# Overlapping the layer boundary and start-up, and reordering the mixer's schedule of projections, attention and top-k rounds

A Trainium2 kernel in raw Bass, reviewed for correctness before it was run.

## The reference

~~~python
import jax, jax.numpy as jnp
from jax import lax
import numpy as np
D_MODEL = 1024
BATCH = 1
SEQ = 1024
DEPTH = 2
PE_DIM = 256
HEAD_DIM = 64
ROPE_THETA = 10000.0
ATT_WIDTH = 3 * D_MODEL // 8
ATT_HEADS = ATT_WIDTH // HEAD_DIM
Q_RANK = D_MODEL // 4
IDX_HEADS = 8
IDX_DIM = 64
TOPK_MAX = 256
Q_BLOCK = 128
RWKV_WIDTH = 3 * D_MODEL // 8
RWKV_HEADS = RWKV_WIDTH // HEAD_DIM
DECAY_RANK = 64
ICLR_RANK = 64
GATE_RANK = 128
GN_EPS = 64e-5
POOL_WINDOWS = (2, 4, 8, 16)
POOL_WIDTH = D_MODEL - ATT_WIDTH - RWKV_WIDTH
POOL_GROUP = POOL_WIDTH // len(POOL_WINDOWS)
A_SIZES = (Q_RANK, HEAD_DIM, HEAD_DIM, IDX_DIM, IDX_HEADS)
B_SIZES = (RWKV_WIDTH, RWKV_WIDTH, RWKV_WIDTH, DECAY_RANK, ICLR_RANK, GATE_RANK)
A_COLS = sum(A_SIZES)
B_COLS = sum(B_SIZES)
N_IN = A_COLS + B_COLS + POOL_WIDTH
MIX_WIDTH = ATT_WIDTH + RWKV_WIDTH + POOL_WIDTH
D_FF = 4 * D_MODEL
ALPHA = (2 * DEPTH) ** 0.25
BETA = (8 * DEPTH) ** -0.25
LN_EPS = 1e-5
RMS_EPS = 1e-6
kernel_name = 'hymba_dsa_rwkv7_pool_deepnorm'
def _split(z, sizes):
    offs = np.cumsum(sizes)[:-1].tolist()
    return jnp.split(z, offs, axis=-1)
def layer_norm(x, g, b):
    xf = x.astype(jnp.float32)
    mu = xf.mean(-1, keepdims=True)
    var = jnp.square(xf - mu).mean(-1, keepdims=True)
    return ((xf - mu) * lax.rsqrt(var + LN_EPS) * g + b).astype(x.dtype)
def rms_norm(x, g):
    xf = x.astype(jnp.float32)
    return (xf * lax.rsqrt(jnp.square(xf).mean(-1, keepdims=True) + RMS_EPS) * g).astype(x.dtype)
def rotary_tables(positions):
    inv_freq = ROPE_THETA ** (-jnp.arange(0, HEAD_DIM, 2, dtype=jnp.float32) / HEAD_DIM)
    ang = positions.astype(jnp.float32)[..., None] * inv_freq
    return jnp.cos(ang)[:, :, None, :], jnp.sin(ang)[:, :, None, :]
def rotary(x, cos, sin):
    x1, x2 = jnp.split(x.astype(jnp.float32), 2, axis=-1)
    return jnp.concatenate([x1 * cos - x2 * sin, x2 * cos + x1 * sin], axis=-1).astype(x.dtype)
def token_shift(z):
    return jnp.pad(z, ((0, 0), (1, 0), (0, 0)))[:, :-1]
def dsa_sparse_attention(q, iq, iw, k, v, ik):
    B, S = q.shape[0], q.shape[1]
    topk = min(TOPK_MAX, S // 4)
    nblk = S // Q_BLOCK
    key_pos = jnp.arange(S)
    gather = jax.vmap(lambda a, i: a[i])
    def to_blocks(a):
        return jnp.moveaxis(a.reshape((B, nblk, Q_BLOCK) + a.shape[2:]), 1, 0)
    def block(args):
        qb, iqb, iwb, tb = args
        logits = jnp.einsum('bqhd,bsd->bqhs', iqb, ik, preferred_element_type=jnp.float32) * IDX_DIM ** -0.5
        score = jnp.einsum('bqhs,bqh->bqs', jax.nn.relu(logits), iwb.astype(jnp.float32))
        causal = key_pos[None, :] <= tb[:, None]
        score = jnp.where(causal[None], score, -jnp.inf)
        _, sel = lax.top_k(score, topk)
        k_sel = gather(k, sel)
        v_sel = gather(v, sel)
        s = jnp.einsum('bqhd,bqkd->bqhk', qb, k_sel, preferred_element_type=jnp.float32) * HEAD_DIM ** -0.5
        valid = sel <= tb[None, :, None]
        s = jnp.where(valid[:, :, None, :], s, -jnp.inf)
        pr = jax.nn.softmax(s, axis=-1)
        return jnp.einsum('bqhk,bqkd->bqhd', pr.astype(v.dtype), v_sel)
    t_blocks = jnp.arange(S).reshape(nblk, Q_BLOCK)
    out = lax.map(block, (to_blocks(q), to_blocks(iq), to_blocks(iw), t_blocks))
    return jnp.moveaxis(out, 0, 1).reshape(B, S, -1)
def rwkv7_time_mix(zb, mu, w0, w2, a0, a2, g2, k_k, k_a, r_k, lnx_g, lnx_b):
    f32 = jnp.float32
    B, S = zb.shape[0], zb.shape[1]
    zb = zb + (token_shift(zb) - zb) * mu
    r, k, v, wl, al, gl = _split(zb, B_SIZES)
    w = -jax.nn.softplus(-(w0 + jnp.tanh(wl) @ w2)) - 0.5
    decay = jnp.exp(-jnp.exp(w.astype(f32)))
    a = jax.nn.sigmoid(a0 + al @ a2)
    g = jax.nn.sigmoid(gl) @ g2
    heads = lambda t: t.astype(f32).reshape(B, S, RWKV_HEADS, HEAD_DIM)
    kk = heads(k * k_k)
    kk = kk / jnp.maximum(jnp.sqrt(jnp.sum(kk * kk, -1, keepdims=True)), 1e-12)
    k = k * (1.0 + (a - 1.0) * k_a)
    r_h, k_h, v_h, a_h, w_h = heads(r), heads(k), heads(v), heads(a), heads(decay)
    xs = tuple(jnp.moveaxis(t, 1, 0) for t in (r_h, w_h, k_h, v_h, -kk, kk * a_h))
    def step(state, inp):
        r_t, w_t, k_t, v_t, a_t, b_t = inp
        sa = jnp.einsum('bhij,bhj->bhi', state, a_t)
        state = state * w_t[:, :, None, :] + sa[..., None] * b_t[:, :, None, :] + v_t[..., None] * k_t[:, :, None, :]
        return state, jnp.einsum('bhij,bhj->bhi', state, r_t)
    s0 = jnp.zeros((B, RWKV_HEADS, HEAD_DIM, HEAD_DIM), f32)
    _, y = lax.scan(step, s0, xs)
    y = jnp.moveaxis(y, 0, 1)
    ym = y.mean(-1, keepdims=True)
    yv = jnp.square(y - ym).mean(-1, keepdims=True)
    yn = ((y - ym) * lax.rsqrt(yv + GN_EPS)).reshape(B, S, RWKV_WIDTH) * lnx_g + lnx_b
    bonus = (jnp.sum(r_h * k_h * r_k, -1, keepdims=True) * v_h).reshape(B, S, RWKV_WIDTH)
    return ((yn + bonus) * g).astype(zb.dtype)
def multiscale_pool(zc, pool_w, pool_scale):
    B, S = zc.shape[0], zc.shape[1]
    zf = zc.astype(jnp.float32).reshape(B, S, len(POOL_WINDOWS), POOL_GROUP)
    cs = jnp.pad(jnp.cumsum(zf, axis=1), ((0, 0), (1, 0), (0, 0), (0, 0)))
    t = jnp.arange(S)
    outs = []
    for gi, win in enumerate(POOL_WINDOWS):
        c = cs[:, :, gi]
        lagged = jnp.pad(c, ((0, 0), (win, 0), (0, 0)))[:, :S + 1]
        wsum = c[:, 1:] - lagged[:, 1:]
        count = jnp.minimum(t + 1, win).astype(jnp.float32)[None, :, None]
        outs.append(wsum / count - zf[:, :, gi])
    pooled = jnp.stack(outs, axis=2).astype(zc.dtype)
    mixed = jnp.einsum('bsgc,gcd->bsgd', pooled, pool_w)
    return mixed.reshape(B, S, POOL_WIDTH) * pool_scale
def hybrid_mixer(x, cos, sin, w_in, w_uq, w_uqi, attn_norm_g, rwkv_mu, rwkv_w0, rwkv_w2, rwkv_a0,
                 rwkv_a2, rwkv_g2, rwkv_k_k, rwkv_k_a, rwkv_r_k, rwkv_lnx_g, rwkv_lnx_b, pool_w,
                 pool_scale, w_out):
    B, S = x.shape[0], x.shape[1]
    z = x @ w_in
    za, zb, zc = _split(z, (A_COLS, B_COLS, POOL_WIDTH))
    cq, ka, va, ik, iw = _split(za, A_SIZES)
    q = rotary((cq @ w_uq).reshape(B, S, ATT_HEADS, HEAD_DIM), cos, sin)
    iq = rotary((cq @ w_uqi).reshape(B, S, IDX_HEADS, IDX_DIM), cos, sin)
    ka = rotary(ka[:, :, None, :], cos, sin)[:, :, 0]
    ik = rotary(ik[:, :, None, :], cos, sin)[:, :, 0]
    o_a = dsa_sparse_attention(q, iq, iw * IDX_HEADS ** -0.5, ka, va, ik)
    o_a = rms_norm(o_a, attn_norm_g)
    o_b = rwkv7_time_mix(zb, rwkv_mu, rwkv_w0, rwkv_w2, rwkv_a0, rwkv_a2, rwkv_g2, rwkv_k_k,
                         rwkv_k_a, rwkv_r_k, rwkv_lnx_g, rwkv_lnx_b)
    o_c = multiscale_pool(zc, pool_w, pool_scale)
    return jnp.concatenate([o_a, o_b, o_c], axis=-1) @ w_out
def setup_inputs(seed: int = 0) -> dict:
    key = jax.random.key(seed)
    keys = jax.random.split(key, 40)
    ctr = [0]
    f32 = jnp.float32
    def nk():
        ctr[0] += 1
        return keys[ctr[0] - 1]
    def nrm(shape, scale):
        return jax.random.normal(nk(), shape, f32) * scale
    def gain(shape):
        return 1.0 + nrm(shape, 0.02)
    def unif(shape, lo, hi):
        return jax.random.uniform(nk(), shape, f32, lo, hi)
    L = DEPTH
    return {
        'x': nrm((BATCH, SEQ, D_MODEL), 1.0),
        'p': nrm((DEPTH, BATCH, SEQ, PE_DIM), 1.0),
        'positions': jnp.tile(jnp.arange(SEQ, dtype=jnp.int32)[None, :], (BATCH, 1)),
        'ln_emb_g': gain((D_MODEL,)),
        'ln_emb_b': nrm((D_MODEL,), 0.01),
        'w_in': nrm((L, D_MODEL, N_IN), D_MODEL ** -0.5),
        'w_uq': nrm((L, Q_RANK, ATT_WIDTH), Q_RANK ** -0.5),
        'w_uqi': nrm((L, Q_RANK, IDX_HEADS * IDX_DIM), Q_RANK ** -0.5),
        'attn_norm_g': gain((L, ATT_WIDTH)),
        'rwkv_mu': unif((L, B_COLS), 0.0, 1.0),
        'rwkv_w0': unif((L, RWKV_WIDTH), -6.0, -1.0),
        'rwkv_w2': nrm((L, DECAY_RANK, RWKV_WIDTH), 0.5 * DECAY_RANK ** -0.5),
        'rwkv_a0': nrm((L, RWKV_WIDTH), 0.1),
        'rwkv_a2': nrm((L, ICLR_RANK, RWKV_WIDTH), ICLR_RANK ** -0.5),
        'rwkv_g2': nrm((L, GATE_RANK, RWKV_WIDTH), GATE_RANK ** -0.5),
        'rwkv_k_k': 0.85 + nrm((L, RWKV_WIDTH), 0.02),
        'rwkv_k_a': gain((L, RWKV_WIDTH)),
        'rwkv_r_k': nrm((L, RWKV_HEADS, HEAD_DIM), 0.1),
        'rwkv_lnx_g': gain((L, RWKV_WIDTH)),
        'rwkv_lnx_b': nrm((L, RWKV_WIDTH), 0.01),
        'pool_w': nrm((L, len(POOL_WINDOWS), POOL_GROUP, POOL_GROUP), POOL_GROUP ** -0.5),
        'pool_scale': gain((L, POOL_WIDTH)),
        'w_out': nrm((L, MIX_WIDTH, D_MODEL), BETA * MIX_WIDTH ** -0.5),
        'ln1_g': gain((L, D_MODEL)),
        'ln1_b': nrm((L, D_MODEL), 0.01),
        'mlp_w1': nrm((L, D_MODEL, D_FF), D_MODEL ** -0.5),
        'mlp_w2': nrm((L, D_FF, D_MODEL), BETA * D_FF ** -0.5),
        'pe_proj': nrm((L, PE_DIM, D_MODEL), BETA * PE_DIM ** -0.5),
        'pe_gate': nrm((L, D_MODEL, D_MODEL), D_MODEL ** -0.5),
        'pe_gate_b': nrm((L, D_MODEL), 0.01),
        'ln2_g': gain((L, D_MODEL)),
        'ln2_b': nrm((L, D_MODEL), 0.01),
    }
def reference(x, p, positions, ln_emb_g, ln_emb_b, w_in, w_uq, w_uqi, attn_norm_g, rwkv_mu, rwkv_w0,
              rwkv_w2, rwkv_a0, rwkv_a2, rwkv_g2, rwkv_k_k, rwkv_k_a, rwkv_r_k, rwkv_lnx_g, rwkv_lnx_b,
              pool_w, pool_scale, w_out, ln1_g, ln1_b, mlp_w1, mlp_w2, pe_proj, pe_gate, pe_gate_b,
              ln2_g, ln2_b):
    cos, sin = rotary_tables(positions)
    x = layer_norm(x, ln_emb_g, ln_emb_b)
    for i in range(DEPTH):
        mix = hybrid_mixer(x, cos, sin, w_in[i], w_uq[i], w_uqi[i], attn_norm_g[i], rwkv_mu[i],
                           rwkv_w0[i], rwkv_w2[i], rwkv_a0[i], rwkv_a2[i], rwkv_g2[i], rwkv_k_k[i],
                           rwkv_k_a[i], rwkv_r_k[i], rwkv_lnx_g[i], rwkv_lnx_b[i], pool_w[i],
                           pool_scale[i], w_out[i])
        x = layer_norm(ALPHA * x + mix, ln1_g[i], ln1_b[i])
        ffn = jnp.square(jax.nn.relu(x @ mlp_w1[i])) @ mlp_w2[i]
        ple = jax.nn.sigmoid(x @ pe_gate[i] + pe_gate_b[i]) * (p[i] @ pe_proj[i])
        x = layer_norm(ALPHA * x + ffn + ple, ln2_g[i], ln2_b[i])
    return x
_drawn_inputs = setup_inputs
def setup_inputs(seed=0):
    import zlib
    import numpy as np
    out = dict(_drawn_inputs(seed))
    spreads = {}
    factors = {'attn_norm_g': 7.072,
     'rwkv_w2': 8.0,
     'rwkv_a0': 7.19,
     'rwkv_k_k': 31.314,
     'rwkv_k_a': 8.0,
     'rwkv_lnx_g': 22.499,
     'rwkv_lnx_b': 29.995,
     'pool_scale': 8.0,
     'ln1_b': 3.047,
     'pe_gate_b': 26.742,
     'ln2_b': 2.952}
    for name, (base, spread) in spreads.items():
        noise = np.random.default_rng([zlib.crc32(name.encode()), seed]).standard_normal(out[name].shape)
        drawn = base * np.exp(spread * noise) if base else spread * noise
        out[name] = __import__('jax').numpy.asarray(drawn.astype(out[name].dtype))
    for name, factor in factors.items():
        out[name] = (out[name] * factor).astype(out[name].dtype)
    return out
~~~

## The kernel before

This version passed the check below.

Parts that the change does not touch are left out, as marked.

~~~python
from contextlib import ExitStack
import numpy as np
import concourse.bass as bass
from concourse import mybir
F32 = mybir.dt.float32
F32R = mybir.dt.float32r
I32 = mybir.dt.int32
ALU = mybir.AluOpType
ACT = mybir.ActivationFunctionType
ds = bass.ds
P = 128
DM = 1024
S = 1024
DEPTH = 2
KT = DM // P
HALF = 512
NB = S // P
HD = 64
NH = 6
NP = NH // 2
IH = 8
TOPK = 256
FIRST_TOPK = TOPK // P
CH = 64
LEVELS = 5
DFF = 4096
FB = 8
FT = DFF // FB // P
ALPHA = (2 * DEPTH) ** 0.25
LN_EPS = 1e-5
RMS_EPS = 1e-6
GN_EPS = 64e-5
DECAY = float(np.exp(-0.5))
BIG = -1e30
TWO_PI = 2 * np.pi
# ... lines 36 to 38 left out
MAGIC = 1.5 * 2 ** 23
PI_SAFE = 3.1415925
ZW = 18
KIK, KIKSW, CQ0, CQ1, VAIW, PZ0, PZ1, WA, GL = range(9)
R0, K0, V0 = 9, 12, 15
BR, BK, BV, BW, BG = 0, 3, 6, 9, 10
B_OF = {WA: BW, GL: BG, **{R0 + i: BR + i for i in range(3)}, **{K0 + i: BK + i for i in range(3)},
        **{V0 + i: BV + i for i in range(3)}}
PCOL = {}
_n = 0
for _name, _w in (("mu", 11), ("w0", 3), ("a0", 3), ("kk", 3), ("ka", 3), ("rk", 3), ("lg", 3), ("lb", 3),
                  ("ag", 3), ("ps", 2), ("l1g", 8), ("l1b", 8), ("gb", 8), ("l2g", 8), ("l2b", 8)):
    PCOL[_name] = _n
    _n += _w
NPAR = _n
CC = {}
_n = 0
for _name, _w in (("ident", P), ("block", P), ("mean", P), ("causal", P), ("invf", 1), ("sgn", 1),
                  ("invc", 32), ("invw", 2)):
    CC[_name] = _n
# ... lines 59 to 61 left out
RING = 4
GAP = 2
N_F = 2 * FT
N_WOUT, N_GATE, N_MLP = KT, KT + GAP, FB * N_F
W_LAYER = ZW + N_WOUT + N_GATE + N_MLP
MLP0 = ZW + N_WOUT + N_GATE
GAP_SLOTS = [(MLP0 - 1 - i) % RING for i in range(GAP)]
assert W_LAYER % RING == 0 and MLP0 % RING == 0 and N_F % RING == 0 and 2 * FT == KT
ATTENTION = [("s", 0), ("s", 1), ("lg", 2), ("lg", 3), ("pt", 0), ("pt", 1), ("pv", 0), ("s", 2), ("pv", 1), ("s", 3),
             ("lg", 4), ("lg", 5), ("pt", 2), ("pt", 3), ("pv", 2), ("s", 4), ("pv", 3), ("s", 5), ("lg", 6), ("lg", 7),
             ("pt", 4), ("pt", 5), ("pv", 4), ("pv", 5), ("fin", 0)]
ROUNDS = TOPK // 8
Z_HALVES = {2: 2, 3: 3, 4: 4, 5: 4, 6: 6, 7: 6}
def attention_items(b, lg=None):
    items = [("lg", lg, 0), ("lg", lg, 1)] if lg else []
    return items + [(what, lg if what == "lg" else b, h) for what, h in ATTENTION if what != "lg" or lg]
def spread_in(items, extra):
    out, k = [], 0
    for i, item in enumerate(items):
        while k < len(extra) and (2 * k + 1) * len(items) <= 2 * i * len(extra):
            out.append(extra[k])
            k += 1
        out.append(item)
    return out + extra[k:]
def mix_plan():
    z = [("z", i, hf) for i in range(ZW) for hf in range(2)]
    first = FIRST_TOPK
    plan = z[:8] + [("iq", first, 0), ("q", 0, 0)] + z[8:10] + [("vt", 0, 0)]
    plan += [("lg", first, h) for h in range(IH)] + [("iq", first + 1, 0)]
    at, shifted = 10, 5
    for b in range(first, NB):
        items = []
        if b == first:
            items += attention_items(0) + [("q", 1, 0)]
        items += attention_items(b - 1, b + 1 if b + 1 < NB else None)
        if b + 2 < NB:
            items.append(("iq", b + 2, 0))
        items.append(("q", b, 0))
        items = spread_in(items, z[at:at + Z_HALVES[b]])
        at += Z_HALVES[b]
        plan += spread_in(items, [("round", b, i) for i in range(ROUNDS)])
        plan.append(("bias", b, 0))
        plan += [("shift", i, 0) for i in range(shifted, at // 2)]
        shifted = at // 2
    plan += z[at:] + attention_items(NB - 1) + [("shift", i, 0) for i in range(shifted, ZW)] + [("rms", 0, 0)]
    return plan
class Bank:
    def __init__(self, full, free, uses, silent=()):
        self.full, self.free = full, free
        self.n = len(uses)
        self.at = {u: i for i, u in enumerate(uses)}
        loud = [u for u in uses if u not in silent]
        self.n_full = len(loud)
        self.at_full = {u: i for i, u in enumerate(loud)}
        assert len(self.at) == self.n
    def before(self, turn, use):
        return turn * self.n + (self.at[use] + 1)
    def written(self, turn, use):
        return turn * self.n_full + (self.at_full[use] + 1)
    def read(self, turn, use):
        return turn * self.n + (self.at[use] + 2)
def trunk(nc, xT, pT, pos, w_in, w_uq, w_lr, w_pool, w_out, w_gate, w_pe, w_1, w_2, par, emb, con1, con2, out):
    cs_dram = nc.dram_tensor("cs_scratch", (2, P, S), F32, kind="Internal").ap()
    with ExitStack() as ctx:
        def sb(name, shape, scope=ctx, dt=F32):
            return scope.enter_context(nc.sbuf_tensor(name, shape, dt))
        def sem(name):
            return ctx.enter_context(nc.semaphore(name))
        C1 = sb("C1", [P, NC1])
        PAR = sb("PAR", [P, NPAR])
        EMB = sb("EMB", [P, 2 * KT])
        WR = sb("WR", [P, RING, KT, P])
        def cc(name, w=P):
            return C1[:, CC[name]:CC[name] + w]
        def par_col(name, i):
            return PAR[:, PCOL[name] + i:PCOL[name] + i + 1]
        ident, block_ones, mean_ones, causal = cc("ident"), cc("block"), cc("mean"), cc("causal")
        ff = ExitStack()
        XH = sb("XH", [P, KT, S], ff, F32R)
        XL = sb("XL", [P, KT, S], ff, F32R)
        HH = sb("HH", [P, FT, S], ff, F32R)
        HL = sb("HL", [P, FT, S], ff, F32R)
# ... lines 144 to 146 left out
        MH = sb("MH", [P, KT, S], ff, F32R)
        ff.close()
        X = sb("X", [P, KT, S])
        A3 = sb("A3", [P, 3, S])
        PZ = sb("PZ", [P, 2, S])
        BZ = sb("BZ", [P, 11, S])
        KA2 = A3[:, 2, :]
        m = ExitStack()
        CT = sb("CT", [P, S], m)
        ST = sb("ST", [P, S], m)
        IK2 = sb("IK2", [P, S], m)
        VT = sb("VT", [P, NB, 72], m)
        IW = sb("IW", [P, NB, IH], m)
        UQ = sb("UQ", [P, 14, 2, P], m)
        SC = sb("SC", [P, 2, S], m)
        WK = sb("WK", [P, 2, S], m)
        R = sb("R", [P, 2, S], m)
        PB = sb("PB", [P, 2, S], m)
        PT = sb("PT", [P, 2, NB, P], m)
        QT = sb("QT", [P, 3, P], m)
        IQ = sb("IQ", [P, 4, P], m)
        T2 = sb("T2", [P, 4, P], m)
        OT = sb("OT", [P, NB, NH, HD], m)
        NM = sb("NM", [P, NB, NH], m)
        MX = sb("MX", [P, NB, NH], m)
        SM = sb("SM", [P, NB, NH], m)
        SI = sb("SI", [P, NB, NH], m)
        M8 = sb("M8", [P, 8], m)
        SS = sb("SS", [P, NB], m)
        SD = sb("SD", [P, NB], m)
        SHT = sb("SHT", [P, HALF], m)
        m.close()
        m = ExitStack()
        KK = sb("KK", [P, 3, S], m)
        KA = sb("KA", [P, 3, S], m)
        LP = sb("LP", [P, 3, S], m)
        LG = sb("LG", [P, 3, P], m)
# ... lines 184 to 186 left out
        LWA = sb("LWA", [P, 2, 3, P], pre)
        PW = sb("PW", [P, 2, P], pre)
        T1 = sb("T1", [P, S], pre)
        T3 = sb("T3", [P, S], pre)
        RSM = sb("RSM", [P, S], pre)
        PA = sb("PA", [P, S], pre)
        PC = sb("PC", [P, S], pre)
# ... lines 194 to 196 left out
        PX = sb("PX", [P, 3, 2, CH + 1], loop)
        PI = sb("PI", [P, 3, P], loop)
        AR = sb("AR", [P, 3, 2, P], loop)
        BT = sb("BT", [P, 3, P], loop)
        KTL = sb("KTL", [P, 3, P], loop)
        BH = sb("BH", [P, 3, P], loop)
        KH = sb("KH", [P, 3, P], loop)
        RHS = sb("RHS", [P, NH, P], loop)
        VTOK = sb("VTOK", [P, NH, HD], loop)
        BTOK = sb("BTOK", [P, NH, HD], loop)
        KTOK = sb("KTOK", [P, NH, HD], loop)
        AM = sb("AM", [P, NH, 4, P], loop)
        BM = sb("BM", [P, 2, NH, P], loop)
        TI = sb("TI", [P, NH, P], loop)
        TT = sb("TT", [P, NH, P], loop)
        XS = sb("XS", [P, NH, P], loop)
        WU = XS
        VS = BZ[:, BW, 0:3 * P].rearrange("p (a b) -> p a b", a=3)
        NS = BZ[:, BW, 3 * P:6 * P].rearrange("p (c a b) -> p c a b", c=2, a=3)
        GT = AM[:, 0:3, 2, :]
        MT = AM[:, 3:6, 2, :]
# ... lines 218 to 226 left out
        Y = sb("Y", [P, KT, S], m)
        WH = sb("WH", [P, 2, KT, P], m, F32R)
        WL = sb("WL", [P, 2, KT, P], m, F32R)
        SQ = sb("SQ", [P, 2, HALF], m)
        STD = sb("STD", [P, 2, HALF], m)
        RST = sb("RST", [P, 2, HALF], m)
        out_only = ExitStack()
        ML = sb("ML", [P, KT, S], out_only, F32R)
        out_only.close()
        PE_IN = sb("PE_IN", [P, 2, S], m)
        PEW = sb("PEW", [P, KT, 2, P], m)
        RB = sb("RB", [P, 4, HALF], m)
        m.close()
        banks = [ctx.enter_context(nc.psum_tensor(f"bank{i}", [P, HALF], F32)) for i in range(4)]
        wide1 = ctx.enter_context(nc.psum_tensor("wide1", [P, 2 * HALF], F32))
        wide2 = ctx.enter_context(nc.psum_tensor("wide2", [P, 2 * HALF], F32))
        BK_ = [banks[0][:, :], banks[1][:, :], banks[2][:, :], banks[3][:, :], wide1[:, 0:HALF], wide1[:, HALF:],
               wide2[:, 0:HALF], wide2[:, HALF:]]
        WIDE = [wide1, wide2]
        NARROW = [BK_[2], BK_[3]]
# ... lines 247 to 254 left out
        MEETS = 4
        def met_value(L, n):
            return L * (4 * MEETS) + 4 * (n + 2)
        cos_ready, cs_ready = sem("cos_ready"), sem("cs_ready")
# ... lines 259 to 277 left out
        NTOP = NB - FIRST_TOPK
# ... lines 279 to 303 left out
        N_TILDE = 6
# ... lines 305 to 308 left out
        N_DENSE = FT + KT
        D_USES = (N_WOUT + KT + FB * N_DENSE) // 2
# ... lines 311 to 318 left out
        N_SPLIT = N_WOUT + KT + FB * N_F
        def split_seq(i):
            return i - ZW - (GAP if i >= MLP0 else 0)
        def last_tile(i):
            if i < MLP0:
                return i - ZW
            j = i - MLP0
            return N_WOUT + KT + (j if j < FT else FT + 2 * (j - FT) + 1)
        mixed = [A3[:, i, :] for i in range(3)] + [BZ[:, BR + i, :] for i in range(3)] + [PZ[:, i, :] for i in range(2)]
        block = ctx.enter_context(nc.Block())
        def hs(hf):
            return slice(hf * HALF, (hf + 1) * HALF)
        def meet(e, L, n):
            e.drain().then_inc(met, 1)
            e.wait_ge(met, met_value(L, n))
            settle(e)
        def settle(e):
# ... lines 336 to 339 left out
            return 16 * (i // RING + 1 - (i >= MLP0 and i % RING in GAP_SLOTS))
        def spread(ap, n):
            return ap.unsqueeze(1).broadcast_to([ap.shape[0], n, ap.shape[1]])
        @block.sync
        def _(e):
            e.dma_start(C1[:, :], con1).then_inc(con_landed, 16)
            e.dma_start(EMB[:, :], emb).then_inc(con_landed, 16)
            e.dma_start(BZ[:, 0, :].bitcast(I32), pos.broadcast_to([P, S])).then_inc(pos_landed, 16)
            e.dma_start(Y[:, :, :], xT).then_inc(x_landed, 16)
            e.wait_ge(cos_ready, 1)
            e.dma_start(cs_dram[0], BZ[:, 4, :]).then_inc(cs_stored, 16)
            e.dma_start(cs_dram[1], BZ[:, 5, :]).then_inc(cs_stored, 16)
            e.wait_ge(cs_stored, 32)
            def weight_block(L, i):
                e.wait_ge(w_used, L * W_LAYER + (i + 1))
                if i < ZW:
                    src = w_in[ds(L, 1), i]
                elif i < ZW + N_WOUT:
                    src = w_out[ds(L, 1), i - ZW]
                else:
                    src = w_gate[ds(L, 1), i - ZW - N_WOUT]
                e.dma_start(WR[:, i % RING, :, :], src[0]).then_inc(w_landed[i % RING], 16)
            with e.Fori(0, DEPTH) as L:
                for i in range(RING):
                    weight_block(L, i)
                e.wait_ge(met, met_value(L, -1))
                e.dma_start(PAR[:, :], par[ds(L, 1)][0]).then_inc(par_landed, 16)
                e.dma_start(CT[:, :], cs_dram[0]).then_inc(layer_landed, 16)
                e.dma_start(ST[:, :], cs_dram[1]).then_inc(layer_landed, 16)
                e.dma_start(UQ[:, :, :, :], w_uq[ds(L, 1)][0]).then_inc(layer_landed, 16)
                weight_block(L, 4)
                weight_block(L, 5)
                e.wait_ge(kik_done, L + 1)
                e.dma_start(A3[HD:P, 2, :], A3[0:HD, 2, :]).then_inc(dup_landed, 16)
                e.dma_start(IK2[0:HD, :], IK2[HD:P, :]).then_inc(dup_landed, 16)
                for i in range(6, ZW + RING):
                    weight_block(L, i)
                e.wait_ge(met, met_value(L, 0))
                e.dma_start(C2[:, :], con2).then_inc(rwkv_landed, 16)
                e.dma_start(LG[:, :, :], w_lr[ds(L, 1)][0, :, 2]).then_inc(rwkv_landed, 16)
                e.dma_start(LWA[:, :, :, :], w_lr[ds(L, 1)][0, :, 0:2]).then_inc(rwkv_landed, 16)
                e.dma_start(PW[:, :, :], w_pool[ds(L, 1)][0]).then_inc(rwkv_landed, 16)
                e.wait_ge(met, met_value(L, 2))
                settle(e)
                for i in range(ZW + RING, MLP0 - GAP):
# ... lines 385 to 390 left out
                with e.Fori(0, FB) as f:
                    for i in range(N_F):
                        e.wait_ge(w_used, L * W_LAYER + f * N_F + (MLP0 + i + 1))
                        src = w_1 if i < FT else w_2
                        e.dma_start(WR[:, i % RING, :, :], src[ds(L * FB + f, 1), i % FT][0])\
                         .then_inc(w_landed[i % RING], 16)
            e.wait_ge(ln_out, 16 * (1 + 2 * DEPTH))
            e.dma_start(out, X[:, :, :]).then_inc(out_stored, 16)
            e.wait_ge(out_stored, 16)
        @block.tensor
        def _(e):
            def layer_norm(u):
                for hf in range(2):
                    for kt in range(KT):
# ... lines 405 to 412 left out
            e.sem_inc(w_used, RING)
            for b in zbank + wide + [narrow] + prep + rb + pb:
                e.sem_inc(b.free, 1)
            for s in d_free + pe_free:
                e.sem_inc(s, 1)
            e.sem_inc(relu_used, 2)
            e.wait_ge(con_landed, 32)
            e.wait_ge(x_landed, 16)
            layer_norm(0)
            meet(e, 0, -1)
            def ring_wait(L, i):
                e.wait_ge(w_landed[i % RING], L * landed_per_layer(i % RING) + landed_before(i))
            def z_half(L, i, hf):
                if hf == 0:
                    ring_wait(L, i)
                e.wait_ge(zbank[hf].free, zbank[hf].before(L, i))
                for kt in range(KT):
                    mm = e.matmul(BK_[hf], WR[:, i % RING, kt, :], X[:, kt, hs(hf)], start=kt == 0, stop=kt == KT - 1)
                mm.then_inc((zbank[0].full, w_used)[hf], 1)
            def from_cq(L, use, blk, n):
                b = use[1]
                e.wait_ge(narrow.free, narrow.before(L, use))
                for sw in range(2):
                    for i in range(n):
                        for kt in range(2):
                            mm = e.matmul(NARROW[sw][:, i * P:(i + 1) * P], UQ[:, blk + sw * n + i, kt, :],
                                          A3[:, kt, b * P:(b + 1) * P], start=kt == 0, stop=kt == 1)
                mm.then_inc(narrow.full, 1)
            def logits(L, b, h):
                n, w, lo = (b + 1) * P, h % 2, HD * (h % 2)
                if h == 0:
                    e.wait_ge(narrow.free, narrow.read(L, ("iq", b)))
                e.wait_ge(wide[w].free, wide[w].before(L, ("lg", b, h)))
                for c in range(0, n, HALF):
                    c1 = min(n, c + HALF)
# ... lines 448 to 450 left out
            def attention(L, what, b, h):
# ... lines 452 to 461 left out
                elif what == "pt":
# ... lines 463 to 466 left out
                    mm.then_inc(wide[w].full, 1)
                else:
                    if h == 0:
                        e.wait_ge(narrow.free, narrow.before(L, ("pv", b)))
# ... lines 471 to 475 left out
            def rwkv_tile(T):
                def free(bank, use):
                    e.wait_ge(rb[bank].free, rb[bank].before(T, use))
                for bank, use, src, ready in ((0, "tA", None, 1), (1, "tV", VS, 0), (2, "tB", BH, 4), (3, "tK", KH, 5)):
                    if ready:
                        e.wait_ge(tilde_ready, T * N_TILDE + ready)
                    else:
                        e.wait_ge(v_staged, T + 1)
                    free(bank, use)
                    for p in range(NP):
                        mm = e.transpose(BK_[bank][:, p * P:(p + 1) * P], AR[:, p, 0, :] if src is None else src[:, p, :],
                                         ident)
                    mm.then_inc(rb[bank].full, 1)
# ... lines 489 to 602 left out
                        e.matmul(o, WU[:, h, HD:P], AM[:, h, 1, :], start=True, stop=False)
                        e.matmul(o, VTOK[:, h, :], AM[:, h, 3, :], start=False, stop=False)
                        for c in range(2):
                            mm = e.matmul(BK_[bank][po:po + HD, p * P + c * CH:p * P + (c + 1) * CH],
                                          ST8[po:po + HD, c, p, :], GT[po:po + HD, p, CH * c:CH * (c + 1)],
                                          start=False, stop=c == 1)
                    mm.then_inc(rb[bank].full, 1)
                chain(1)
            with e.Fori(0, DEPTH) as L:
                e.wait_ge(layer_landed, L * 48 + 48)
                for kind, b, h in plan:
                    if kind == "z":
                        z_half(L, b, h)
                    elif kind == "iq":
                        if b == FIRST_TOPK:
                            for hf in range(2):
                                e.wait_ge(zbank[hf].free, zbank[hf].read(L, CQ1))
                        from_cq(L, (kind, b), 6, 4)
                    elif kind == "q":
                        from_cq(L, (kind, b), 0, 3)
                    elif kind == "vt":
                        for hf in range(2):
                            e.wait_ge(zbank[hf].free, zbank[hf].read(L, VAIW))
                        e.wait_ge(narrow.free, narrow.before(L, (kind, b)))
                        for kt in range(NB):
                            mm = e.transpose(NARROW[kt // 4][:, (kt % 4) * P:(kt % 4 + 1) * P], PT[:, 0, kt, :], ident)
                        mm.then_inc(narrow.full, 1)
                        e.wait_ge(dup_landed, L * 32 + 32)
                    elif kind == "lg":
                        logits(L, b, h)
                    elif kind in ("s", "pt", "pv"):
                        attention(L, kind, b, h)
                    elif kind == "rms":
                        e.wait_ge(rms_done, L + 1)
                        for c in range(3):
# ... lines 638 to 641 left out
                            mm.then_inc(wide[w].full, 1)
                meet(e, L, 0)
                e.wait_ge(rwkv_landed, L * 64 + 64)
                for what, i in prep_seq:
# ... lines 646 to 650 left out
                    for hf in range(2):
# ... lines 652 to 656 left out
                        elif what == "n":
                            e.wait_ge(key_sq, L * 6 + (2 * i + hf + 1))
                            mm = e.matmul(BK_[2 * n + hf], block_ones, T1[:, hs(hf)], start=True, stop=True)
                        else:
                            mm = e.matmul(BK_[2 * n + hf], PW[:, i, :], PZ[:, i, hs(hf)], start=True, stop=True)
                        mm.then_inc(b.full, 1)
                meet(e, L, 1)
                with e.Fori(0, NB) as t:
                    rwkv_tile(L * NB + t)
                for bank in (0, 1, 2, 3, 5):
                    e.wait_ge(rb[bank].free, rb[bank].before(L * NB + NB, loop_uses[bank][0]))
                for i in range(NP):
# ... lines 669 to 682 left out
                    for hf in range(2):
                        b = pb[2 + hf]
                        e.wait_ge(b.free, b.before(L, ("gate", i)))
                        e.matmul(BK_[2 + hf], LG[:, i, :], BZ[:, BG, hs(hf)], start=True, stop=True).then_inc(b.full, 1)
                meet(e, L, 2)
                def dense(n, i, ws, high, low, kts=KT, f=0, ready=None):
                    e.wait_ge(w_low, L * N_SPLIT + f * N_F + (split_seq(i) + 1))
# ... lines 690 to 701 left out
                for mt in range(KT):
                    dense(mt, ZW + mt, lambda kt: kt, MH, ML,
                          ready=(lambda kt, hf: e.wait_ge(m_low, L * KT + (kt + 1)) if hf == 0 else None)
                          if mt == 0 else None)
                for b in range(4):
                    e.wait_ge(d_free[b], L * D_USES + (N_WOUT // 2 + 1))
                layer_norm(L * 2 + 1)
                e.wait_ge(pe_landed, L * 32 + 32)
                for mt in range(KT):
                    for hf in range(2):
# ... lines 712 to 718 left out
                        mm.then_inc(pe_full[b], 1)
                    dense(N_WOUT + mt, ZW + N_WOUT + mt, lambda kt: kt, XH, XL,
                          ready=(lambda kt, hf: e.wait_ge(low_x, L * 16 + (hf * KT + kt + 1))) if mt == 0 else None)
                with e.Fori(0, FB) as f:
                    for j in range(FT):
                        dense(N_WOUT + KT + j, MLP0 + j, lambda kt: kt, XH, XL, f=f)
                    for n in range(KT):
                        dense(N_WOUT + KT + FT + n, MLP0 + FT + n // 2, lambda kt: n % 2 * FT + kt, HH, HL, FT, f,
                              (lambda kt, hf: e.wait_ge(low_ready, L * (2 * FT * FB) + f * (2 * FT) + (2 * kt + hf + 1)))
                              if n == 0 else None)
                for b in range(4):
                    e.wait_ge(d_free[b], L * D_USES + (D_USES + 1))
                layer_norm(L * 2 + 2)
                meet(e, L, 3)
        @block.scalar
        def _(e):
            def layer_norm(u, gain, offset, dst, high=None):
                for n in range(2 * KT):
                    hf, kt = n // KT, n % KT
                    e.wait_ge(ln_xc, u * 16 + (n + 1))
                    if n >= 2:
                        e.wait_ge(ln_sqf, u * 16 + (n - 1))
                    e.activation(SQ[:, n % 2, :], Y[:, kt, hs(hf)], ACT.Square).then_inc(ln_sq, 1)
# ... lines 742 to 744 left out
                for n in range(2 * KT + (high is not None)):
                    if n < 2 * KT:
                        hf, kt = n // KT, n % KT
                        e.wait_ge(ln_xn, u * 16 + (n + 1))
                        e.activation(dst[:, kt, hs(hf)], Y[:, kt, hs(hf)], ACT.Identity, bias=offset(kt),
                                     scale=gain(kt)).then_inc(ln_out, 1)
                    if high is not None and n > 0:
                        hf, kt = (n - 1) // KT, (n - 1) % KT
                        e.wait_ge(ln_out, u * 16 + n)
                        e.activation(high[:, kt, hs(hf)], dst[:, kt, hs(hf)], ACT.Copy).then_inc(high_x, 1)
            e.wait_ge(cs_ready, 1)
            e.activation(BZ[:, 4, :], BZ[:, 7, :], ACT.Sin)
            e.activation(BZ[:, 5, :], BZ[:, 6, :], ACT.Sin, scale=cc("sgn", 1)).then_inc(cos_ready, 1)
            layer_norm(0, lambda kt: EMB[:, kt:kt + 1], lambda kt: EMB[:, KT + kt:KT + kt + 1], X)
            meet(e, 0, -1)
            def attention(L, what, b, h):
                n, w, seq = (b + 1) * P, h % 2, b * NH + h
                if what == "s":
                    e.wait_ge(max_ready, L * (NB * NH) + (seq + 1))
                    e.activation(PB[:, w, 0:n], PB[:, w, 0:n], ACT.Exp, bias=NM[:, b, h:h + 1],
                                 scale=HD ** -0.5, accum_out=SM[:, b, h:h + 1]).then_inc(probs_ready, 1)
                else:
                    e.wait_ge(wide[w].full, wide[w].written(L, (what, b, h)))
                    if seq >= 2:
# ... lines 769 to 771 left out
            def exps(t):
                sl = slice(t * P, (t + 1) * P) if isinstance(t, int) else ds(t * P, P)
                for p in range(NP):
                    e.activation(PX[:, p, :, 1:CH + 1], LP[:, p, sl].rearrange("p (c t) -> p c t", c=2), ACT.Exp,
                                 scale=-DECAY).then_inc(exps_ready, 1)
                e.activation(PI[:, :, :], LP[:, :, sl], ACT.Exp, scale=DECAY).then_inc(exps_ready, 1)
                e.activation(VS, BZ[:, BV:BV + 3, sl], ACT.Copy).then_inc(v_staged, 1)
            def rwkv_tile(T, t, more):
                sl = slice(t * P, (t + 1) * P) if isinstance(t, int) else ds(t * P, P)
                def copy(bank, use, dst, src):
                    e.wait_ge(rb[bank].full, rb[bank].written(T, use))
# ... lines 783 to 806 left out
            with e.Fori(0, DEPTH) as L:
                e.wait_ge(par_landed, L * 16 + 16)
                for kind, b, h in plan:
                    if kind == "z" and b >= CQ0:
                        if b in (CQ0, CQ1):
# ... lines 812 to 814 left out
                        elif b in (PZ0, PZ1):
                            dst = PZ[:, b - PZ0, :]
                        else:
                            dst = BZ[:, B_OF[b], :]
                        if h == 0:
                            e.wait_ge(zbank[0].full, zbank[0].written(L, b))
                        else:
                            e.wait_ge(w_used, L * W_LAYER + (RING + b + 1))
                        e.activation(dst[:, hs(h)], BK_[h], ACT.Copy).then_inc(zbank[h].free, 1)
                    elif kind == "lg":
                        n, w = (b + 1) * P, h % 2
                        e.wait_ge(wide[w].full, wide[w].written(L, ("lg", b, h)))
                        e.wait_ge(relu_used, L * (NTOP * IH) + ((b - FIRST_TOPK) * IH + h + 1))
                        e.activation(R[:, w, 0:n], WIDE[w][:, 0:n], ACT.Relu).then_inc(wide[w].free, 1)
                    elif kind in ("s", "pt"):
# ... lines 830 to 930 left out
        def _(e):
# ... lines 932 to 980 left out
            with e.Fori(0, DEPTH) as L:
# ... lines 982 to 984 left out
                e.tensor_copy(WK[:, 1, P:2 * P], causal).then_inc(bias_ready, 1)
                for kind, b, _ in plan:
                    if kind == "bias":
                        n, w = (b + 1) * P, b % 2
# ... lines 989 to 993 left out
                    elif kind == "shift" and b in B_OF:
                        for hf in range(2):
                            e.wait_ge(zbank[hf].free, zbank[hf].read(L, b))
                        shift(BZ[:, B_OF[b], :], par_col("mu", B_OF[b]))
                meet(e, L, 0)
                for j in range(2):
                    z, src, dst = PZ[:, j, :], PZ[:, j, :], PA
                    for step in (1, 2) if j == 0 else (1, 2, 4, 8):
                        e.tensor_copy(dst[:, 0:step], src[:, 0:step])
                        e.tensor_tensor(dst[:, step:S], src[:, step:S], src[:, 0:S - step], ALU.add)
                        e.drain()
                        src, dst = dst, (PC if dst is PA else PA)
                    for lo, win in ((0, dst), (HD, src)):
                        q = slice(lo, lo + HD)
# ... lines 1008 to 1013 left out
                    e.drain().then_inc(pool_ready, 1)
                meet(e, L, 1)
                e.wait_ge(px_ones, L + 1)
                tilde(L * NB, 0)
# ... lines 1018 to 1020 left out
                level_masks(L * NB + (NB - 1))
                meet(e, L, 2)
                def split_low(i, f=0):
                    s = split_seq(i) % 2
# ... lines 1025 to 1027 left out
                    e.drain().then_inc(w_used, 1 + GAP * (i == MLP0 - GAP - 1))
                for i in range(ZW, MLP0 - GAP):
                    split_low(i)
                with e.Fori(0, FB) as f:
                    for i in range(N_F):
                        split_low(MLP0 + i, f)
                meet(e, L, 3)
        @block.vector
        def _(e):
            def layer_norm(u):
                for hf in range(2):
                    e.wait_ge(ln_mu, u * 2 + (hf + 1))
                    for kt in range(KT):
                        e.tensor_tensor(Y[:, kt, hs(hf)], Y[:, kt, hs(hf)], BK_[4 + hf], ALU.subtract)\
                         .then_inc(ln_xc, 1)
                for hf in range(2):
                    e.wait_ge(ln_std, u * 2 + (hf + 1))
                    e.reciprocal(RST[:, hf, :], STD[:, hf, :])
                    e.drain()
                    for kt in range(KT):
                        e.tensor_tensor(Y[:, kt, hs(hf)], Y[:, kt, hs(hf)], RST[:, hf, :], ALU.mult)\
                         .then_inc(ln_xn, 1)
            e.wait_ge(con_landed, 32)
            e.wait_ge(pos_landed, 16)
            e.tensor_copy(BZ[:, 1, :], BZ[:, 0, :].bitcast(I32))
            e.drain()
            e.tensor_scalar(BZ[:, 1, :], BZ[:, 1, :], cc("invf", 1), None, ALU.mult)
            e.drain()
            for j, quarter in ((6, 0.0), (7, 0.25)):
                e.tensor_scalar(BZ[:, 2, :], BZ[:, 1, :], 1 / TWO_PI, quarter, ALU.mult, ALU.add)
                e.drain()
                e.tensor_scalar(BZ[:, 2, :], BZ[:, 2, :], MAGIC, None, ALU.add)
                e.drain()
                e.tensor_scalar(BZ[:, 2, :], BZ[:, 2, :], MAGIC, None, ALU.subtract)
                e.drain()
                e.scalar_tensor_tensor(BZ[:, 3, :], BZ[:, 2, :], -C1F, BZ[:, 1, :], ALU.mult, ALU.add)
                e.drain()
                e.scalar_tensor_tensor(BZ[:, 3, :], BZ[:, 2, :], -C2F, BZ[:, 3, :], ALU.mult, ALU.add)
                e.drain()
                e.scalar_tensor_tensor(BZ[:, j, :], BZ[:, 2, :], -C3F, BZ[:, 3, :], ALU.mult, ALU.add)
                e.drain()
                if quarter:
                    e.tensor_scalar(BZ[:, j, :], BZ[:, j, :], float(np.pi / 2), None, ALU.add)
                    e.drain()
                e.tensor_scalar(BZ[:, j, :], BZ[:, j, :], PI_SAFE, -PI_SAFE, ALU.min, ALU.max)
                e.drain()
            e.drain().then_inc(cs_ready, 1)
            e.wait_ge(x_landed, 16)
            layer_norm(0)
            meet(e, 0, -1)
            def rotate(L, use, dst, n):
                b = use[1]
                q = slice(b * P, (b + 1) * P)
                ps = [NARROW[i][:, 0:n * P].rearrange("p (a t) -> p a t", a=n) for i in range(2)]
                e.wait_ge(narrow.full, narrow.written(L, use))
                e.tensor_tensor(dst[:, :, :], ps[0], spread(CT[:, q], n), ALU.mult)
                e.tensor_tensor(T2[:, 0:n, :], ps[1], spread(ST[:, q], n), ALU.mult)
                e.drain()
                e.tensor_tensor(dst[:, :, :], dst[:, :, :], T2[:, 0:n, :], ALU.add).then_inc(narrow.free, 1)
            def scores(L, b, h):
                n, s, w = (b + 1) * P, b % 2, h % 2
                if h == 0 and b >= FIRST_TOPK + 2:
                    e.wait_ge(bias_ready, L * NB + (b - 1))
                e.wait_ge(wide[w].free, wide[w].read(L, ("lg", b, h)))
                if h == 0:
                    e.tensor_scalar(SC[:, s, 0:n], R[:, w, 0:n], IW[:, b, h:h + 1], None, ALU.mult)\
                     .then_inc(relu_used, 1)
                else:
                    e.scalar_tensor_tensor(SC[:, s, 0:n], R[:, w, 0:n], IW[:, b, h:h + 1], SC[:, s, 0:n],
                                           ALU.mult, ALU.add).then_inc(relu_used, 1)
                e.drain()
                if h == IH - 1:
                    e.tensor_tensor(SC[:, s, b * P:n], SC[:, s, b * P:n], causal, ALU.add)
                    e.drain()
            def topk_round(L, b, i):
                n, s = (b + 1) * P, b % 2
                work = WK[:, s, 0:n]
                src = work if i else SC[:, s, 0:n]
                e.max(M8[:, :], src)
                e.drain()
                e.match_replace(work, M8[:, :], src, BIG)
                if i < ROUNDS - 1:
                    e.drain()
                else:
                    e.drain().then_inc(topk_done, 1)
            def maximum(L, b, h):
                n, w = (b + 1) * P, h % 2
                bias = WK[:, b % 2, 0:n] if b else causal
                if h == 0:
                    e.wait_ge(bias_ready, L * NB + (b + 1))
                e.wait_ge(wide[w].full, wide[w].written(L, ("s", b, h)))
                settle(e)
                e.tensor_tensor_reduce(out=PB[:, w, 0:n], in0=WIDE[w][:, 0:n], in1=bias, scale=1.0,
                                       scalar=-3e38, op0=ALU.add, op1=ALU.max, accum_out=MX[:, b, h:h + 1])\
                 .then_inc(wide[w].free, 1)
# ... lines 1123 to 1125 left out
            def finish_attention(L, b):
# ... lines 1127 to 1132 left out
                o = OT[:, b, :, :].rearrange("p h c -> p (h c)")
                e.tensor_tensor_reduce(out=T2[:, 0:3, :].rearrange("p a t -> p (a t)"), in0=o, in1=o, scale=1.0,
                                       scalar=0.0, op0=ALU.mult, op1=ALU.add, accum_out=SS[:, b:b + 1])
                e.drain()
# ... lines 1137 to 1182 left out
            with e.Fori(0, DEPTH) as L:
                e.wait_ge(layer_landed, L * 48 + 48)
                for kind, b, h in plan:
                    if kind == "z" and b in (KIK, KIKSW):
# ... lines 1187 to 1361 left out
def kernel(**inputs):
# ... lines 1363 to 1367 left out
    def blocks(w, kt, cols):
        L, _, M = w.shape
# ... lines 1370 to 1414 left out
    for name, v in arrays.items():
        v = _np.ascontiguousarray(v)
        ins[f"in_{name}"] = v
        args.append(nc.dram_tensor(f"in_{name}", v.shape, _mybir.dt.from_np(v.dtype), kind="ExternalInput").ap())
    args.append(nc.dram_tensor("out_T", (P, KT, S), F32, kind="ExternalOutput").ap())
# ... lines 1420 to 1424 left out
~~~

## The change

The change aims to keep the tensor engine busy across layer boundaries. Instead of waiting at the all-engine meeting, it signals its arrival and starts the next layer's first projection as each slice of the normalised `X` appears. It waits for the meeting only before the first index query. Start-up is overlapped too: the scalar engine runs the embedding norm first and stores the rotary tables itself, and the vector engine computes the second angle in the middle of that norm. The mixer plan interleaves attention block 0 with the first logits and gives each block's top-k four rounds of head start.

~~~diff
--- before.py
+++ after.py
@@ -70,9 +70,10 @@
 ATTENTION = [("s", 0), ("s", 1), ("lg", 2), ("lg", 3), ("pt", 0), ("pt", 1), ("pv", 0), ("s", 2), ("pv", 1), ("s", 3),
              ("lg", 4), ("lg", 5), ("pt", 2), ("pt", 3), ("pv", 2), ("s", 4), ("pv", 3), ("s", 5), ("lg", 6), ("lg", 7),
              ("pt", 4), ("pt", 5), ("pv", 4), ("pv", 5), ("fin", 0)]
 ROUNDS = TOPK // 8
-Z_HALVES = {2: 2, 3: 3, 4: 4, 5: 4, 6: 6, 7: 6}
+HEAD_START = 4
+Z_HALVES = {2: 2, 3: 3, 4: 4, 5: 4, 6: 5, 7: 5}
 def attention_items(b, lg=None):
     items = [("lg", lg, 0), ("lg", lg, 1)] if lg else []
     return items + [(what, lg if what == "lg" else b, h) for what, h in ATTENTION if what != "lg" or lg]
 def spread_in(items, extra):
@@ -85,22 +86,21 @@
     return out + extra[k:]
 def mix_plan():
     z = [("z", i, hf) for i in range(ZW) for hf in range(2)]
     first = FIRST_TOPK
-    plan = z[:8] + [("iq", first, 0), ("q", 0, 0)] + z[8:10] + [("vt", 0, 0)]
-    plan += [("lg", first, h) for h in range(IH)] + [("iq", first + 1, 0)]
-    at, shifted = 10, 5
+    plan = z[:9] + [("iq", first, 0), z[9], ("q", 0, 0), z[10], ("vt", 0, 0), z[11]]
+    plan += attention_items(0, first) + [("iq", first + 1, 0), ("q", 1, 0)]
+    at, shifted = 12, 5
     for b in range(first, NB):
-        items = []
-        if b == first:
-            items += attention_items(0) + [("q", 1, 0)]
-        items += attention_items(b - 1, b + 1 if b + 1 < NB else None)
+        items = attention_items(b - 1, b + 1 if b + 1 < NB else None)
+        n = Z_HALVES[b]
+        items = [z[at]] + spread_in(items, z[at + 1:at + n - 1]) + [z[at + n - 1]]
+        at += n
         if b + 2 < NB:
             items.append(("iq", b + 2, 0))
         items.append(("q", b, 0))
-        items = spread_in(items, z[at:at + Z_HALVES[b]])
-        at += Z_HALVES[b]
-        plan += spread_in(items, [("round", b, i) for i in range(ROUNDS)])
+        rounds = [("round", b, i) for i in range(ROUNDS)]
+        plan += items[:1] + rounds[:HEAD_START] + spread_in(items[1:], rounds[HEAD_START:])
         plan.append(("bias", b, 0))
         plan += [("shift", i, 0) for i in range(shifted, at // 2)]
         shifted = at // 2
     plan += z[at:] + attention_items(NB - 1) + [("shift", i, 0) for i in range(shifted, ZW)] + [("rms", 0, 0)]
@@ -345,12 +345,8 @@
             e.dma_start(C1[:, :], con1).then_inc(con_landed, 16)
             e.dma_start(EMB[:, :], emb).then_inc(con_landed, 16)
             e.dma_start(BZ[:, 0, :].bitcast(I32), pos.broadcast_to([P, S])).then_inc(pos_landed, 16)
             e.dma_start(Y[:, :, :], xT).then_inc(x_landed, 16)
-            e.wait_ge(cos_ready, 1)
-            e.dma_start(cs_dram[0], BZ[:, 4, :]).then_inc(cs_stored, 16)
-            e.dma_start(cs_dram[1], BZ[:, 5, :]).then_inc(cs_stored, 16)
-            e.wait_ge(cs_stored, 32)
             def weight_block(L, i):
                 e.wait_ge(w_used, L * W_LAYER + (i + 1))
                 if i < ZW:
                     src = w_in[ds(L, 1), i]
@@ -362,8 +358,9 @@
             with e.Fori(0, DEPTH) as L:
                 for i in range(RING):
                     weight_block(L, i)
                 e.wait_ge(met, met_value(L, -1))
+                e.wait_ge(cs_stored, 32)
                 e.dma_start(PAR[:, :], par[ds(L, 1)][0]).then_inc(par_landed, 16)
                 e.dma_start(CT[:, :], cs_dram[0]).then_inc(layer_landed, 16)
                 e.dma_start(ST[:, :], cs_dram[1]).then_inc(layer_landed, 16)
                 e.dma_start(UQ[:, :, :, :], w_uq[ds(L, 1)][0]).then_inc(layer_landed, 16)
@@ -418,16 +415,18 @@
             e.sem_inc(relu_used, 2)
             e.wait_ge(con_landed, 32)
             e.wait_ge(x_landed, 16)
             layer_norm(0)
-            meet(e, 0, -1)
+            e.drain().then_inc(met, 1)
             def ring_wait(L, i):
                 e.wait_ge(w_landed[i % RING], L * landed_per_layer(i % RING) + landed_before(i))
             def z_half(L, i, hf):
                 if hf == 0:
                     ring_wait(L, i)
                 e.wait_ge(zbank[hf].free, zbank[hf].before(L, i))
                 for kt in range(KT):
+                    if i == 0:
+                        e.wait_ge(ln_out, L * 32 + (hf * KT + kt + 1))
                     mm = e.matmul(BK_[hf], WR[:, i % RING, kt, :], X[:, kt, hs(hf)], start=kt == 0, stop=kt == KT - 1)
                 mm.then_inc((zbank[0].full, w_used)[hf], 1)
             def from_cq(L, use, blk, n):
                 b = use[1]
@@ -608,14 +607,15 @@
                                           start=False, stop=c == 1)
                     mm.then_inc(rb[bank].full, 1)
                 chain(1)
             with e.Fori(0, DEPTH) as L:
-                e.wait_ge(layer_landed, L * 48 + 48)
                 for kind, b, h in plan:
                     if kind == "z":
                         z_half(L, b, h)
                     elif kind == "iq":
                         if b == FIRST_TOPK:
+                            e.wait_ge(met, met_value(L, -1))
+                            e.wait_ge(layer_landed, L * 48 + 48)
                             for hf in range(2):
                                 e.wait_ge(zbank[hf].free, zbank[hf].read(L, CQ1))
                         from_cq(L, (kind, b), 6, 4)
                     elif kind == "q":
@@ -728,9 +728,9 @@
                               if n == 0 else None)
                 for b in range(4):
                     e.wait_ge(d_free[b], L * D_USES + (D_USES + 1))
                 layer_norm(L * 2 + 2)
-                meet(e, L, 3)
+                e.drain().then_inc(met, 1)
         @block.scalar
         def _(e):
             def layer_norm(u, gain, offset, dst, high=None):
                 for n in range(2 * KT):
@@ -751,12 +751,17 @@
                     if high is not None and n > 0:
                         hf, kt = (n - 1) // KT, (n - 1) % KT
                         e.wait_ge(ln_out, u * 16 + n)
                         e.activation(high[:, kt, hs(hf)], dst[:, kt, hs(hf)], ACT.Copy).then_inc(high_x, 1)
+            layer_norm(0, lambda kt: EMB[:, kt:kt + 1], lambda kt: EMB[:, KT + kt:KT + kt + 1], X)
             e.wait_ge(cs_ready, 1)
-            e.activation(BZ[:, 4, :], BZ[:, 7, :], ACT.Sin)
-            e.activation(BZ[:, 5, :], BZ[:, 6, :], ACT.Sin, scale=cc("sgn", 1)).then_inc(cos_ready, 1)
-            layer_norm(0, lambda kt: EMB[:, kt:kt + 1], lambda kt: EMB[:, KT + kt:KT + kt + 1], X)
+            for j in range(2):
+                e.activation(BZ[:, 4 + j, :], BZ[:, 7 - j, :], ACT.Sin, scale=cc("sgn", 1) if j else 1.0)\
+                 .then_inc(cos_ready, 1)
+            for j in range(2):
+                e.wait_ge(cos_ready, j + 1)
+                e.dma_start(cs_dram[j], BZ[:, 4 + j, :]).then_inc(cs_stored, 16)
+            e.wait_ge(cs_stored, 32)
             meet(e, 0, -1)
             def attention(L, what, b, h):
                 n, w, seq = (b + 1) * P, h % 2, b * NH + h
                 if what == "s":
@@ -1033,14 +1038,16 @@
                         split_low(MLP0 + i, f)
                 meet(e, L, 3)
         @block.vector
         def _(e):
-            def layer_norm(u):
+            def layer_norm(u, between=None):
                 for hf in range(2):
                     e.wait_ge(ln_mu, u * 2 + (hf + 1))
                     for kt in range(KT):
                         e.tensor_tensor(Y[:, kt, hs(hf)], Y[:, kt, hs(hf)], BK_[4 + hf], ALU.subtract)\
                          .then_inc(ln_xc, 1)
+                if between:
+                    between()
                 for hf in range(2):
                     e.wait_ge(ln_std, u * 2 + (hf + 1))
                     e.reciprocal(RST[:, hf, :], STD[:, hf, :])
                     e.drain()
@@ -1052,9 +1059,9 @@
             e.tensor_copy(BZ[:, 1, :], BZ[:, 0, :].bitcast(I32))
             e.drain()
             e.tensor_scalar(BZ[:, 1, :], BZ[:, 1, :], cc("invf", 1), None, ALU.mult)
             e.drain()
-            for j, quarter in ((6, 0.0), (7, 0.25)):
+            def reduced_angle(j, quarter):
                 e.tensor_scalar(BZ[:, 2, :], BZ[:, 1, :], 1 / TWO_PI, quarter, ALU.mult, ALU.add)
                 e.drain()
                 e.tensor_scalar(BZ[:, 2, :], BZ[:, 2, :], MAGIC, None, ALU.add)
                 e.drain()
@@ -1070,11 +1077,14 @@
                     e.tensor_scalar(BZ[:, j, :], BZ[:, j, :], float(np.pi / 2), None, ALU.add)
                     e.drain()
                 e.tensor_scalar(BZ[:, j, :], BZ[:, j, :], PI_SAFE, -PI_SAFE, ALU.min, ALU.max)
                 e.drain()
-            e.drain().then_inc(cs_ready, 1)
+            def last_angle():
+                reduced_angle(7, 0.25)
+                e.drain().then_inc(cs_ready, 1)
+            reduced_angle(6, 0.0)
             e.wait_ge(x_landed, 16)
-            layer_norm(0)
+            layer_norm(0, last_angle)
             meet(e, 0, -1)
             def rotate(L, use, dst, n):
                 b = use[1]
                 q = slice(b * P, (b + 1) * P)
~~~

## The check

The check is the build for the chip, then a run in the instruction-level simulator with its race detector on. The run must end, and the outputs must be finite and agree with the reference within bounds. The ways it can end:

A. it passes
B. a data race: two accesses to the same memory (SBUF, PSUM or DRAM) that nothing orders, a PSUM bank conflict among them
C. a semaphore race: a wait that different increments can meet, or an increment or clear that is not ordered with a wait and can change what the wait sees
D. deadlock or hang: instructions wait on each other for ever, whether the build finds the cycle, the simulator stops, or the run times out
E. NaN or inf turns up in an output or on the way
F. wrong values: finite, but they differ from the reference by more than the check allows
G. a read of memory that was never written or still holds another tile's data, or an access out of bounds
H. the build refuses the kernel: no space, an operand or instruction that the hardware rules do not allow, or a check of the builder such as low-precision accumulation
I. the chip stops the program with an error

## The review, before the run

**Plan order.** The projection halves are 12 at the front plus 2+3+4+4+5+5 = 35, with `z[35:]` supplying the last, so all 36 appear once. `iq(b)` precedes `lg(b)`, and `q(b)` precedes `s(b)`. `iq3` follows all eight `lg(2,h)`, so the single `IQ` buffer is safe. `q1` follows every `s(0,h)`, so `QT` is safe. All `lg(b)` items precede round 0 of block b. Each shift covers only completed tiles: `at//2` is 7, 8, 10, 12, 15, 17. `PT[:,0]` is rewritten by `pt(0,0)` only after the PE has passed the `vt` transposes. The `Bank` counts appear to be built from the plan, though those lines are not shown.

**Deadlock.** Tensor increments `met` before its first z, so the other engines can pass the meeting. `z(1,0)` then waits for the vector to free bank 0. Weight blocks 4 and 5 are issued before the `kik_done` wait, so `z(5,0)` ahead of `vt` is fed. No engine waits on a later plan item.

**X and PSUM at the early start.** `e.wait_ge(ln_out, L * 32 + (hf * KT + kt + 1))` matches u = 2L, that is 16u + n + 1. Banks 0 and 1 are clear, because tensor waited on all four `d_free` before the norm. The norm's square root reaches `ln_out` through `ln_std` and `ln_xn`. Narrow and wide banks are first touched after the `met` wait at `iq`. Table and parameter DMAs still wait for all four engines.

**`met`.** It totals 4 + 16 per layer, and `met_value(L,3)` equals `met_value(L+1,-1)`. Tensor's next increment comes after its own deferred wait, so no threshold can be met early.

**Start-up.** `EMB` is ordered through the vector's `con_landed` wait and then `ln_xc`. `cs_ready` follows both angles. `cos_ready` is waited at 1 and 2, and `cs_stored` at the full 32 before scalar meets. The arithmetic is the same as before.

**`w_used`, the least trusted place.** Two engines increment it. Tensor does so at each `z_half` with `hf == 1`. GpSimd does so in `split_low`, with `e.drain().then_inc(w_used, ...)`. The old `meet(e, L, 3)` on tensor put every GpSimd increment of layer L before any tensor increment of layer L+1.

After layer 0 the full count is RING + W_LAYER = W_LAYER + 4. Sync's `e.wait_ge(w_used, L * W_LAYER + (i + 1))` for block (1,3) needs exactly W_LAYER + 4, which is GpSimd's last increment.

Tensor's `z(1,0,1)` now requires only weight block 0, its bank and `ln_out`. Block 0 needs `w_used` at W_LAYER + 1. The `ln_out` chain passes through the last dense tile and its `w_low` wait. The drain that raises `w_used` is the last instruction of `split_low`, so `w_low` must be raised earlier, in the lines left out. That chain therefore covers GpSimd's second-last `w_used` increment but not its last.

With the count at W_LAYER + 3, either GpSimd's final drain or tensor's `z(1,0,1)` matmul can satisfy sync's wait for block (1,3). Nothing shown orders the two. GpSimd takes no visible part in the closing layer norm. `z(1,1)` onward is ordered, because bank 0 is freed only after the vector passes the meeting.

The data would probably survive, since the last subtraction has already read its slot. In simulated time GpSimd should also come first. The ordering that a semaphore check needs is still missing. This is the one suspicion no line closes. The check passes only if the detector accepts the order that happened to occur.

Chances: A 35, B 6, C 49, D 4, E 1, F 2, G 1, H 1, I 1.

Forecast: C

## The result

The version failed with a semaphore race.

~~~text
SemaphoreRace: PE (I-594) increments semaphore 104:w_used from 104 to 105 and is not ordered after SP (I-9672)'s wait for it >= 104, which can be met by Pool (I-7253) (incremented it to 104) and also by this update: on hardware the wait may pass after either.
~~~

## The repair

A later version passed the same check. Against the failing version:

~~~diff
--- before.py
+++ after.py
@@ -416,18 +416,20 @@
             e.wait_ge(con_landed, 32)
             e.wait_ge(x_landed, 16)
             layer_norm(0)
             e.drain().then_inc(met, 1)
             def ring_wait(L, i):
                 e.wait_ge(w_landed[i % RING], L * landed_per_layer(i % RING) + landed_before(i))
             def z_half(L, i, hf):
                 if hf == 0:
                     ring_wait(L, i)
+                    if i == 0:
+                        ring_wait(L, RING - 1)
                 e.wait_ge(zbank[hf].free, zbank[hf].before(L, i))
                 for kt in range(KT):
                     if i == 0:
                         e.wait_ge(ln_out, L * 32 + (hf * KT + kt + 1))
                     mm = e.matmul(BK_[hf], WR[:, i % RING, kt, :], X[:, kt, hs(hf)], start=kt == 0, stop=kt == KT - 1)
                 mm.then_inc((zbank[0].full, w_used)[hf], 1)
             def from_cq(L, use, blk, n):
                 b = use[1]
                 e.wait_ge(narrow.free, narrow.before(L, use))
~~~

## Why

`w_used` is raised by two engines. Tensor raises it once per projection tile, in `mm.then_inc((zbank[0].full, w_used)[hf], 1)` when `hf` is 1. GpSimd raises it in `split_low` with `e.drain().then_inc(w_used, 1 + GAP * (i == MLP0 - GAP - 1))`. Sync waits on it before each DMA into the weight ring `WR`.

**The count.** FT is 4 and N_F is 8, so N_MLP is 64 and W_LAYER is 18 + 8 + 10 + 64 = 100. Tensor starts the semaphore at RING = 4. In the first layer tensor adds 18. GpSimd adds 18 for the output and gate tiles (16 drains, one of which adds 3) and then 64. The total is 104, and GpSimd's last drain makes it.

Sync's wait is `L * W_LAYER + (i + 1)`. A threshold of 104 is block 3 of the second trip, L = 1. First-trip waits go no higher than 7·8 + 36 + 7 + 1 = 100. The increment from 104 to 105 is tensor's first of the second trip: tile 0, second half. These are the three events in the tool's message.

**What the change removed.** The passing version held tensor back in two ways.
- `meet(e, L, 3)` made tensor wait for GpSimd, which meets only after its last `split_low`.
- `e.wait_ge(layer_landed, L * 48 + 48)` stood at the head of the layer loop. Sync issues those DMAs after weight blocks 0 to 3, so this wait also put tensor's first increment after sync's wait for 104.

The change turned the first into a bare `e.drain().then_inc(met, 1)`. It moved the waits on `met` and `layer_landed` down to the first `iq`. Tile 0 comes before that in the plan.

Tile 0 then waited only for weight block 0, its bank and `ln_out`. None of these puts tensor's increment after GpSimd's last one or after sync's wait for 104. If GpSimd's last drain were late, tensor's update would carry the count from 103 to 104 and release sync. In the simulated run GpSimd came first. The checker objects that nothing forces this.

Only that one tensor increment is exposed. Tile 1's first half needs bank 0 freed. Bank 0 is freed by the vector engine, which first passes its own end-of-layer meeting, and that meeting includes GpSimd.

**The repair.** The lines are `if i == 0:` and `ring_wait(L, RING - 1)`, under `if hf == 0`. Tensor now waits until weight block 3 of this layer has landed in slot 3. Sync issues that DMA only after its wait for 104 has passed. The chain is GpSimd's drain, sync's wait, the DMA, tensor's wait, then tensor's increment. Tensor's update can no longer meet the wait, so this is a true ordering and does not merely silence the check.

It adds no cycle. GpSimd reaches 104 without any second-layer increment from tensor. In the first layer tensor's own `sem_inc(w_used, RING)` meets the wait for 4.

Nothing else differs between the failing and passing versions. The new plan order, the early start on `ln_out`, the start-up overlap and the table stores on the scalar queue all passed unchanged.

**Not settled.** No run restores only one of the two removed waits. By the code either should suffice, not run. Part of the body of `split_low` is left out, so the exact point at which it raises `w_low` is not visible. Most of the vector engine's layer loop is left out too, so its end-of-layer meeting and its freeing of bank 0 are inferred from the step of four in `met_value` and the branch on `KIK` and `KIKSW`.

## On a chip

Engines synchronise only through semaphores (the Trainium skill, "Trainium Architecture — The Big Picture"), so on a chip sync could pass its wait on tensor's update and overwrite slot 3, the slot of GpSimd's last split (tile 43, 43 % 4 = 3), before that drain has reported. Harm looks unlikely: tensor's last dense tiles wait on `w_low`, and a whole layer norm follows before the exposed increment. This rests on the printed code, since the lines of `split_low` that would prove the slot already read are left out and no chip run is shown.

## The review in hindsight

The review named the fault and chose the right letter. The deciding step was to ask who else raises `w_used`, and then to put numbers on sync's wait: "Sync's `e.wait_ge(w_used, L * W_LAYER + (i + 1))` for block (1,3) needs exactly W_LAYER + 4, which is GpSimd's last increment." It also predicted that GpSimd would come first in simulated time, as the message shows.

One gap is real. The review credited the old order to the meeting alone: "The old `meet(e, L, 3)` on tensor put every GpSimd increment of layer L before any tensor increment of layer L+1." The removed `e.wait_ge(layer_landed, L * 48 + 48)` was a second guard, because sync issues those DMAs after weight block 3. Seeing this would have pointed at the cure: make tensor wait for something sync issues after its wait for 104.

## What to carry to other kernels

When a full meeting is replaced by finer waits, list every semaphore that engines on both sides of it increment. For each wait near the boundary, work out the threshold and check that an increment from the far side is ordered after that wait or after all the increments meant to meet it. A wait moved later can remove a second ordering that its name does not suggest, as `layer_landed` did for `w_used`. A run in which the right increment happens to come first does not satisfy the race check.
